# A change to a kernel

A Trainium2 kernel in Tile for eight cores. Each change is traced through the code before it is run; then its result is given, and at the end why.

## The inputs

From the reference program:

~~~python
D_MODEL = 1024
BATCH = 1
SEQ = 512
DEPTH = 2
N_META = 16
GRID_W = 64
N_HEADS = 8
N_KV_HEADS = 2
HEAD_DIM = 128
GQA_GROUP = N_HEADS // N_KV_HEADS
ATTN_WIDTH = N_HEADS * HEAD_DIM
KV_WIDTH = N_KV_HEADS * HEAD_DIM
ROT_HALF = HEAD_DIM // 2
ROPE_THETA = 10000.0
Q_BLOCK = 128
F_GROUPS = 4
F_GROUP_DIM = 128
F_WIDTH = F_GROUPS * F_GROUP_DIM
N_BRANCH = 2
IN_WIDTH = 2 * F_WIDTH + 2 * ATTN_WIDTH + 2 * KV_WIDTH + N_BRANCH * D_MODEL
EPS = 1e-6
kernel_name = "hybrid_fnet_axialgqa_gated_encoder"
_drawn_inputs = setup_float32
def setup_float32(seed: int = 0) -> dict:
    key = jax.random.key(0)
    ks = jax.random.split(key, 12)
    f32 = jnp.float32
    x = jax.random.normal(ks[0], (BATCH, SEQ, D_MODEL), f32)
    meta_tokens = jax.random.normal(ks[1], (N_META, D_MODEL), f32)
    norm_g = 1.0 + 0.02 * jax.random.normal(ks[2], (DEPTH, D_MODEL), f32)
    w_in = jax.random.normal(ks[3], (DEPTH, D_MODEL, IN_WIDTH), f32) * D_MODEL ** -0.5
    b_gate = 0.02 * jax.random.normal(ks[4], (DEPTH, N_BRANCH * D_MODEL), f32)
    q_norm_g = 1.0 + 0.02 * jax.random.normal(ks[5], (DEPTH, HEAD_DIM), f32)
    k_norm_g = 1.0 + 0.02 * jax.random.normal(ks[6], (DEPTH, HEAD_DIM), f32)
    w_fmix = jax.random.normal(ks[7], (DEPTH, F_GROUPS, F_GROUP_DIM, F_GROUP_DIM), f32) * F_GROUP_DIM ** -0.5
    w_fproj = jax.random.normal(ks[8], (DEPTH, F_WIDTH, D_MODEL), f32) * F_WIDTH ** -0.5
    w_aproj = jax.random.normal(ks[9], (DEPTH, ATTN_WIDTH, D_MODEL), f32) * ATTN_WIDTH ** -0.5
    w_out = jax.random.normal(ks[10], (DEPTH, D_MODEL, D_MODEL), f32) * D_MODEL ** -0.5
    return {"x": x, "meta_tokens": meta_tokens, "norm_g": norm_g, "w_in": w_in, "b_gate": b_gate,
            "q_norm_g": q_norm_g, "k_norm_g": k_norm_g, "w_fmix": w_fmix, "w_fproj": w_fproj,
            "w_aproj": w_aproj, "w_out": w_out}
def setup_float32(seed=0):
    import zlib
    import numpy as np
    out = dict(_drawn_inputs(seed))
    spreads = {}
    factors = {'norm_g': 5.81, 'b_gate': 8.0, 'q_norm_g': 8.0, 'k_norm_g': 8.0}
    for name, (base, spread) in spreads.items():
        noise = np.random.default_rng([zlib.crc32(name.encode()), seed]).standard_normal(out[name].shape)
        drawn = base * np.exp(spread * noise) if base else spread * noise
        out[name] = __import__('jax').numpy.asarray(drawn.astype(out[name].dtype))
    for name, factor in factors.items():
        out[name] = (out[name] * factor).astype(out[name].dtype)
    return out
def setup_inputs():
    return {k: jnp.asarray(v).astype(jnp.bfloat16) for k, v in setup_float32(0).items()}
~~~

## The kernel

This version passes the check below.

~~~python
import numpy as np
from concourse import mybir
import concourse.bass as bass
AF = mybir.ActivationFunctionType
ALU = mybir.AluOpType
AX = mybir.AxisListType
fp16 = mybir.dt.float16
bf16 = mybir.dt.bfloat16
f32 = mybir.dt.float32
NC = 8
T = 66
S = 528
KD = 8
EPS = 1e-6
GROUPS = [list(range(8))]
def input_shard_spec():
    eight = ("core_a", "core_b", "hbm")
    return {"x": (None, eight, None), "meta_tokens": (eight, None)}
def _positions():
    ref = np.zeros((NC, T), np.int64)
    for r in range(NC):
        ref[r, :64] = 16 + 64 * r + np.arange(64)
        ref[r, 64:] = 2 * r + np.arange(2)
    return ref
def _constants():
    ref = _positions()
    flat = ref.reshape(-1)
    tok = flat - 16
    row = np.where(tok >= 0, tok // 64, 0).astype(np.float64)
    col = np.where(tok >= 0, tok % 64, 0).astype(np.float64)
    inv = 10000.0 ** (-np.arange(0, 64, 2) / 64.0)
    ang = np.zeros((128, S))
    for d in range(128):
        ang[d] = (row if d < 64 else col) * inv[d % 32]
    full = np.stack([np.cos(ang), np.sin(ang)], axis=1).astype(np.float32)
    own = np.ascontiguousarray(full.reshape(128, 2, NC, T).transpose(0, 2, 1, 3))
    rot = np.zeros((128, 128), np.float16)
    for d in range(128):
        if d % 64 < 32:
            rot[d + 32, d] = -1.0
        else:
            rot[d - 32, d] = 1.0
    ph = 2 * np.pi * ((flat[:, None] * flat[None, :]) % S) / S
    order = np.concatenate([ref[:, :64].reshape(-1), ref[:, 64:].reshape(-1)])
    where = {int(v): i for i, v in enumerate(flat)}
    rows = np.array([where[int(v)] for v in order])
    cm = (np.cos(ph) / np.sqrt(S))[rows].astype(np.float16)
    sm = (np.sin(ph) / np.sqrt(S))[rows].astype(np.float16)
    dd = np.arange(128)
    phd = 2 * np.pi * ((dd[:, None] * dd[None, :]) % 128) / 128
    sc = 0.5 / np.sqrt(128)
    csd = np.zeros((128, 2, 128), np.float16)
    for h in range(2):
        csd[:, h, :64] = np.cos(phd)[:, 64 * h:64 * h + 64] * sc
        csd[:, h, 64:] = -np.sin(phd)[:, 64 * h:64 * h + 64] * sc
    eye = np.eye(128, dtype=np.float16)
    eye_bf = (np.eye(128, dtype=np.uint16) * 0x3F80).view(np.float16)
    pack = np.concatenate([eye_bf, eye, rot, csd.reshape(128, 256)], axis=1)
    return pack, full, own, cm, sm
def kernel(tc, ins, outs):
    nc = tc.nc
    x, meta = ins["x"], ins["meta_tokens"]
    w_in, out = ins["w_in"], outs[0]
    pack_n, full_n, own_n, cm_n, sm_n = _constants()
    pack_d, full_d, own_d = nc.inline_tensor(pack_n, name="pack_c"), nc.inline_tensor(full_n, name="rope_c"), nc.inline_tensor(own_n, name="ropeown_c")
    cm_d, sm_d = nc.inline_tensor(cm_n, name="cm_c"), nc.inline_tensor(sm_n, name="sm_c")
    i32 = mybir.dt.int32
    from contextlib import ExitStack
    with ExitStack() as es:
        wp = es.enter_context(tc.sbuf_pool(name="weights", bufs=1))
        sb = es.enter_context(tc.sbuf_pool(name="work", bufs=1))
        pt_pool = es.enter_context(tc.sbuf_pool(name="prob", bufs=2))
        ps2 = es.enter_context(tc.psum_pool(name="ps2", bufs=2))
        ps1 = es.enter_context(tc.psum_pool(name="ps1", bufs=4))
        def big():
            return ps2.tile([128, 2, 512], f32, name="big")
        def small(shape, dt=f32):
            return ps1.tile(shape, dt, name="small")
        def after(inst, earlier):
            tc.add_manual_dep(inst.ins, earlier.ins.name, mybir.DependencyInfo(mybir.DependencyClass.Sync, mybir.DependencyReason.DATA), reason="order of transfers")
        issued = []
        gate = []
        def dma(out, in_, kb):
            d = nc.sync.dma_start(out=out, in_=in_)
            if gate:
                after(d, gate.pop())
            room = 1024 - kb
            for e, sz in reversed(issued):
                room -= sz
                if room < 0:
                    after(d, e)
                    break
            issued.append((d, kb))
            return d
        pack = wp.tile([128, 640], fp16, name="pack")
        xo = sb.tile([T, 1024], bf16, name="xo")
        dma(xo[0:64, :], x[0], 0)
        dma(xo[64:66, :], meta[:, :], 0)
        vec = sb.tile([24, 128], bf16, name="vec")
        nc.scalar.dma_start(out=vec[0:16, :], in_=ins["norm_g"][:, :].rearrange("l (k p) -> (l k) p", p=128))
        nc.scalar.dma_start(out=pack[:], in_=pack_d[:, :])
        one = sb.tile([128, 1], f32, name="one")
        nc.vector.memset(one[:], 0.0)
        tc.keep_in_program_order(nc.scalar.activation(one[:], one[:], AF.Exp))
        nc.gpsimd.dma_start(out=vec[16:18, :], in_=ins["q_norm_g"][:, :])
        nc.gpsimd.dma_start(out=vec[18:20, :], in_=ins["k_norm_g"][:, :])
        idb = pack[:, 0:128].bitcast(bf16)
        id16, rot = pack[:, 128:256], pack[:, 256:384]
        csd = pack[:, 384:640].rearrange("p (h c) -> p h c", h=2)
        W = [dict(), dict()]
        def load_cols(l, nm, start, n, step=256, tag=None):
            t = wp.tile([128, KD, n], bf16, name=f"{nm}{l}", tag=tag or f"{nm}{l}")
            v = w_in[l][:, bass.ds(start, n)].rearrange("(k p) c -> p k c", p=128)
            st = min(KD, max(1, step * 4 // n))
            for a in range(0, KD, st):
                dma(t[:, a:a + st], v[:, a:a + st], st * n // 4)
            W[l][nm] = t
        def load_rows(l, nm, src, kt, tag=None):
            t = wp.tile([128, kt, 1024], bf16, name=f"{nm}{l}", tag=tag or f"{nm}{l}")
            v = src[l].rearrange("(k p) c -> p k c", p=128)
            for a in range(kt):
                dma(t[:, a:a + 1], v[:, a:a + 1], 256)
            W[l][nm] = t
        load_cols(0, "k", 2048, 256)
        pid = nc.sync.partition_id()
        ropeo = wp.tile([128, 2, T], f32, name="ropeo")
        dma(ropeo[:], own_d[:, bass.ds(pid, 1)].rearrange("p o i t -> p (o i) t"), 66)
        w_q0 = wp.tile([128, KD, 1024], bf16, name="q0", tag="aprojB")
        q0_v = w_in[0][:, 1024:2048].rearrange("(k p) c -> p k c", p=128)
        q0_loads = [dma(w_q0[:, :, 256 * a:256 * a + 256], q0_v[:, :, 256 * a:256 * a + 256], 512) for a in range(4)]
        load_cols(0, "v", 2304, 256)
        vb = ins["b_gate"][:, :].rearrange("l (b r c) -> r (l b) c", b=2, c=128)
        dma(vec[20:24, :], vb[bass.ds(pid, 1)].rearrange("o a c -> (o a) c"), 1)
        cm = wp.tile([128, 4, S], fp16, name="cm")
        sm = wp.tile([128, 4, S], fp16, name="sm")
        cm5 = wp.tile([16, S], fp16, name="cm5")
        sm5 = wp.tile([16, S], fp16, name="sm5")
        rope = wp.tile([128, 2, S], f32, name="rope")
        def load_layer_a(l, part=None):
            if part != 1:
                if l == 1:
                    load_cols(l, "k", 2048, 256)
                    load_cols(l, "v", 2304, 256)
                    load_cols(l, "q", pid * 128 + 1024, 128)
                load_cols(l, "ag", pid * 128 + 2560, 128)
                load_cols(l, "fv", pid * 64, 64)
            if part == 0:
                return
            if l == 0:
                for t, t5, d in ((cm, cm5, cm_d), (sm, sm5, sm_d)):
                    for a in range(2):
                        dma(t[:, 2 * a:2 * a + 2], d[256 * a:256 * a + 256, :].rearrange("(j p) s -> p j s", p=128), 264)
                    dma(t5[:], d[512:528, :], 16)
            load_cols(l, "gf", pid * 128 + 3584, 128)
            load_cols(l, "ga", pid * 128 + 4608, 128)
            load_cols(l, "fg", 512, 512)
            t = wp.tile([128, 4, 128], bf16, name=f"fmix{l}")
            dma(t[:], ins["w_fmix"][l].rearrange("g c d -> c g d"), 128)
            W[l]["fmix"] = t
        def load_layer_b(l):
            load_rows(l, "fproj", ins["w_fproj"], 4, tag="fproj")
            load_rows(l, "aproj", ins["w_aproj"], 8, tag="aproj" + "AB"[l])
            load_rows(l, "wout", ins["w_out"], 8, tag="wout")
        onesd = wp.tile([128, 128], bf16, name="onesd")
        nc.vector.memset(onesd[:], 1.0 / 128)
        onesf = wp.tile([128, 128], f32, name="onesf")
        nc.vector.memset(onesf[:], 1.0 / 128)
        onesn = wp.tile([128, 128], bf16, name="onesn")
        nc.vector.memset(onesn[:], 1.0 / 1024)
        def rsqrt(src, shape, nm, pool, xx=None):
            y = pool.tile(shape, f32, name=nm + "y")
            t = pool.tile(shape, f32, name=nm + "t")
            if xx is None:
                xx = pool.tile(shape, f32, name=nm + "x")
                nc.vector.tensor_scalar(xx[:], src, EPS, None, ALU.add)
            nc.vector.tensor_scalar(y[:].bitcast(i32), xx[:].bitcast(i32), -0.5, 1597463007.0, ALU.mult, ALU.add)
            for _ in range(2):
                nc.vector.tensor_tensor(t[:], y[:], y[:], ALU.mult)
                nc.vector.scalar_tensor_tensor(t[:], t[:], -0.5, xx[:], ALU.mult, ALU.mult)
                nc.vector.scalar_tensor_tensor(y[:], t[:], 1.5, y[:], ALU.add, ALU.mult)
            return y
        def exchange(dst, src, stream=None, behind=None, **kw):
            return exchange_n([(dst, src, kw)], stream, behind)
        def exchange_n(parts, stream=None, behind=None):
            dsts = [p[0] for p in parts]
            with tc.collective(replica_groups=GROUPS, shared_outs=dsts, sems=1, stream=stream) as cc:
                (recv,) = cc.sems
                inc = 0
                for i, (dst, src, kw) in enumerate(parts):
                    inc += cc.remote_dma_broadcast_einops(dst, src, remote_sem=recv, **kw)
                    if i == 0 and behind is not None:
                        after(cc.last_trigger, behind)
                cc.wait_inc(recv, inc, acquire=dsts)
                return cc.last_trigger
        wrm = sb.tile([128, 512], bf16, name="wrm", tag="gsend")
        nc.vector.memset(wrm[:], 0.0)
        def keep_clock(n, cols=512):
            p = big()
            for _ in range(n):
                nc.tensor.matmul(p[:, 0, 0:cols], wrm[:, 0:128], wrm[:, 0:cols], start=True, stop=True)
        keep_clock(11)
        keep_clock(6, 256)
        hp = small([128, KD, T], bf16)
        for k in range(KD):
            nc.tensor.transpose(hp[:, k, :], xo[:, k * 128:(k + 1) * 128], idb[0:T, 0:T])
        vp = small([128, 24], bf16)
        nc.tensor.transpose(vp[:, 0:20], vec[0:20, :], idb[0:20, 0:20])
        vt = wp.tile([128, 24], f32, name="vt")
        nc.vector.tensor_copy(vt[:, 0:20], vp[:, 0:20])
        qg = wp.tile([128, 2], f32, name="qg")
        nc.vector.tensor_scalar(qg[:], vt[:, 16:18], 128.0 ** -0.5, None, ALU.mult)
        kg = vt[:, 18:20]
        bgt = wp.tile([128, 4], f32, name="bgt")
        mask = wp.tile([16, NC], f32, name="mask")
        nc.vector.tensor_reduce(mask[:], id16[0:16, 0:16].rearrange("p (r t) -> p r t", t=2), AX.X, ALU.add)
        h = sb.tile([128, KD, T], f32, name="h0", tag="hA")
        hsrc = hp
        for l in range(2):
            precise = l == 0
            w = W[l]
            ng = vt[:, 8 * l:8 * l + 8]
            hs = sb.tile([128, KD, T], bf16, name="hs")
            hg = sb.tile([128, KD, T], f32, name="hg")
            xh = sb.tile([128, KD, T], fp16, name="xh")
            halves = (slice(0, 4), slice(4, 8))
            for sl in halves:
                nc.vector.tensor_tensor(hg[:, sl], hsrc[:, sl], ng[:, sl].unsqueeze(2).to_broadcast([128, 4, T]), ALU.mult)
            if precise:
                xgh = sb.tile([128, KD, T], bf16, name="xgh")
                xgl = sb.tile([128, KD, T], bf16, name="xgl")
                for sl in halves:
                    nc.scalar.copy(xgh[:, sl], hg[:, sl])
                for sl in halves:
                    nc.vector.tensor_tensor(xgl[:, sl], hg[:, sl], xgh[:, sl], ALU.subtract)
            for sl in halves:
                nc.scalar.activation(hs[:, sl], hsrc[:, sl], AF.Square)
            msp = small([128, T])
            for k in range(KD):
                nc.tensor.matmul(msp[:], onesn[:], hs[:, k, :], start=k == 0, stop=k == KD - 1)
            def normalize():
                rs = rsqrt(msp[:], [128, T], "rs", sb)
                nc.vector.tensor_tensor(xh[:], hg[:], rs[:].unsqueeze(1).to_broadcast([128, KD, T]), ALU.mult)
            if precise:
                e2 = sb.tile([128, T], f32, name="e2")
                nc.vector.tensor_scalar(e2[:], msp[:], EPS, EPS * EPS, ALU.mult, ALU.add)
                e2d = sb.tile([128, 2, 64], f32, name="e2d")
                e2m = sb.tile([128, 8, 2], f32, name="e2m")
            else:
                normalize()
            parts_own = [xgh, xgl] if precise else [xh]
            xa = sb.tile([128, NC, KD, T], fp16, name="xa")
            if not precise:
                exchange(xa[:], xh[:], repeat="R p k t -> S p R k t")
            kps = small([128, 2, T])
            for hd in range(2):
                n = 0
                for src in parts_own:
                    for k in range(KD):
                        nc.tensor.matmul(kps[:, hd, :], w["k"][:, k, hd * 128:hd * 128 + 128], src[:, k, :],
                                         start=n == 0, stop=n == KD * len(parts_own) - 1)
                        n += 1
            def v_proj():
                vps = small([T, 256])
                for k in range(KD):
                    nc.tensor.matmul(vps[:], xh[:, k, :], w["v"][:, k, :], start=k == 0, stop=k == KD - 1)
                for hd in range(2):
                    vsrc = vps[:, hd * 128:hd * 128 + 128].unsqueeze(1).to_broadcast([T, 4, 128])
                    nc.scalar.copy(vsend[:, 4 * hd:4 * hd + 4, :], vsrc)
            sdt = f32 if precise else bf16
            ones_s = onesf if precise else onesd
            kh0 = sb.tile([128, 2, T], fp16, name="kh0")
            nc.scalar.activation(kh0[:], kps[:], AF.Copy, scale=kg[:, l:l + 1])
            ksq = sb.tile([128, 2, T], sdt, name=f"ksq{l}", tag="ksq")
            nc.scalar.activation(ksq[:], kps[:], AF.Square)
            chain = [kh0]
            if precise:
                kl0 = sb.tile([128, 2, T], fp16, name="kl0")
                nc.vector.scalar_tensor_tensor(kl0[:], kps[:], kg[:, l:l + 1], kh0[:], ALU.mult, ALU.subtract)
                chain.append(kl0)
            kt1 = sb.tile([128, 2, T], f32, name="kt1")
            nc.vector.scalar_tensor_tensor(kt1[:], kps[:], kg[:, l:l + 1], ropeo[:, 0:1, :].to_broadcast([128, 2, T]), ALU.mult, ALU.mult)
            kaux = small([128, 2, 2, T])
            nc.tensor.matmul(kaux[:, 0], ones_s[:], ksq[:], start=True, stop=True)
            for i, c in enumerate(chain):
                nc.tensor.matmul(kaux[:, 1], rot, c[:], start=i == 0, stop=i == len(chain) - 1)
            kt2 = sb.tile([128, 2, T], f32, name="kt2")
            nc.vector.tensor_tensor(kt2[:], kaux[:, 1], ropeo[:, 1:2, :].to_broadcast([128, 2, T]), ALU.mult)
            nc.vector.tensor_tensor(kt1[:], kt1[:], kt2[:], ALU.add)
            if precise:
                kx = sb.tile([128, 2, T], f32, name="kx")
                nc.vector.tensor_tensor(kx[:], kaux[:, 0], e2[:].unsqueeze(1).to_broadcast([128, 2, T]), ALU.add)
                krs = rsqrt(None, [128, 2, T], "krs", sb, xx=kx)
            else:
                krs = rsqrt(kaux[:, 0], [128, 2, T], "krs", sb)
            nk = 2 if precise else 1
            kf = sb.tile([128, 2, T], f32, name="kf")
            ksend = sb.tile([128, NC, nk, T], fp16, name=f"ksend{l}", tag="ksend")
            nc.vector.tensor_tensor(kf[:], kt1[:], krs[:], ALU.mult)
            for hd in range(2):
                bsrc = kf[:, hd, :].unsqueeze(1).to_broadcast([128, 4, T])
                nc.scalar.copy(ksend[:, 4 * hd:4 * hd + 4, 0, :], bsrc)
                if precise:
                    nc.vector.tensor_tensor(ksend[:, 4 * hd:4 * hd + 4, 1, :], bsrc, ksend[:, 4 * hd:4 * hd + 4, 0, :], ALU.subtract)
            kT = sb.tile([128, NC, nk, T], fp16, name=f"kT{l}", tag="kT")
            vsend = sb.tile([T, NC, 128], fp16, name="vsend")
            va = sb.tile([128, 4, 128], fp16, name="va")
            v5 = sb.tile([16, 128], fp16, name="v5")
            def send_v():
                exchange_n([(va[:], vsend[0:64], dict(rearrange="R (j p) S f -> S (R p) j f", sizes=dict(j=4, p=16))),
                            (v5[:], vsend[64:66], dict(rearrange="R p S f -> S (R p) f"))], stream="kv")
            exchange(kT[:], ksend[:], rearrange="R p S i t -> S p R i t", stream="kv")
            if not precise:
                v_proj()
                send_v()
            qh = sb.tile([128, S], fp16, name="qh")
            qrs = sb.tile([128, 5], f32, name="qrs")
            if precise:
                qs_ = sb.tile([128, 2, NC, 64], fp16, name="qs_")
                qsm = sb.tile([128, NC, 4], fp16, name="qsm")
                rsend = sb.tile([128, NC, 2], f32, name="rsend")
                nc.vector.tensor_copy(e2d[:], e2[:, 0:64].unsqueeze(1).to_broadcast([128, 2, 64]))
                nc.vector.tensor_copy(e2m[:], e2[:, 64:66].unsqueeze(1).to_broadcast([128, 8, 2]))
                qms = small([128, 2, 9])
                nc.vector.memset(qms[:, 1], 1.0)
                nc.tensor.matmul(qms[:, 0, 8:9], e2d[:].rearrange("p a t -> p (a t)"), onesf[:, 0:1], start=True, stop=True)
                nc.tensor.matmul(qms[0:16, 1, 8:9], e2m[:].rearrange("p a t -> p (a t)"), onesf[:, 0:1], start=True, stop=True)
                for half in range(2):
                    if half == 1:
                        normalize()
                    qp = small([128, 4, T])
                    for i in range(4):
                        n = 0
                        for src in parts_own:
                            for k in range(KD):
                                c = (4 * half + i) * 128
                                nc.tensor.matmul(qp[:, i, :], w_q0[:, k, c:c + 128], src[:, k, :], start=n == 0, stop=n == 2 * KD - 1)
                                n += 1
                    g1 = qg[:, l:l + 1]
                    qh0 = sb.tile([128, 4, T], fp16, name=f"qh0{half}")
                    nc.scalar.activation(qh0[:], qp[:], AF.Copy, scale=g1)
                    ql0 = sb.tile([128, 4, T], fp16, name=f"ql0{half}")
                    nc.vector.scalar_tensor_tensor(ql0[:], qp[:], g1, qh0[:], ALU.mult, ALU.subtract)
                    qsq = sb.tile([128, 4, 2, 64], f32, name=f"qsq{half}")
                    qsqm = sb.tile([128, 4, 8, 2], f32, name=f"qsqm{half}")
                    nc.scalar.activation(qsq[:], qp[:, :, 0:64].unsqueeze(2).to_broadcast([128, 4, 2, 64]), AF.Square)
                    nc.scalar.activation(qsqm[:], qp[:, :, 64:66].unsqueeze(2).to_broadcast([128, 4, 8, 2]), AF.Square)
                    qt1 = sb.tile([128, 4, T], f32, name=f"qt1{half}")
                    nc.vector.scalar_tensor_tensor(qt1[:], qp[:], g1, ropeo[:, 0:1, :].to_broadcast([128, 4, T]), ALU.mult, ALU.mult)
                    qro = small([128, 4, T])
                    nc.tensor.matmul(qro[:], rot, qh0[:], start=True, stop=False)
                    nc.tensor.matmul(qro[:], rot, ql0[:], start=False, stop=True)
                    for i in range(4):
                        hh = 4 * half + i
                        nc.tensor.matmul(qms[:, 0, hh:hh + 1], qsq[:, i].rearrange("p a t -> p (a t)"), onesf[:, 0:1], start=True, stop=True)
                        nc.tensor.matmul(qms[0:16, 1, hh:hh + 1], qsqm[:, i].rearrange("p a t -> p (a t)"), onesf[:, 0:1], start=True, stop=True)
                    qt2 = sb.tile([128, 4, T], f32, name=f"qt2{half}")
                    nc.vector.tensor_tensor(qt2[:], qro[:], ropeo[:, 1:2, :].to_broadcast([128, 4, T]), ALU.mult)
                    nc.vector.tensor_tensor(qt1[:], qt1[:], qt2[:], ALU.add)
                    hd4 = slice(4 * half, 4 * half + 4)
                    nc.scalar.copy(qs_[:, 0, hd4, :], qt1[:, :, 0:64])
                    nc.scalar.copy(qsm[:, hd4, 0:2], qt1[:, :, 64:66])
                    nc.vector.tensor_tensor(qs_[:, 1, hd4, :], qt1[:, :, 0:64], qs_[:, 0, hd4, :], ALU.subtract)
                    nc.vector.tensor_tensor(qsm[:, hd4, 2:4], qt1[:, :, 64:66], qsm[:, hd4, 0:2], ALU.subtract)
                qx = sb.tile([128, 2, NC], f32, name="qx")
                qe = sb.tile([128, 2], f32, name="qe")
                nc.vector.tensor_copy(qe[:].unsqueeze(2), qms[:, :, 8:9])
                nc.vector.tensor_tensor(qx[:], qms[:, :, 0:8], qe[:].unsqueeze(2).to_broadcast([128, 2, NC]), ALU.add)
                qr = rsqrt(None, [128, 2, NC], "qr", sb, xx=qx)
                nc.vector.tensor_copy(rsend[:], qr[:].rearrange("p i r -> p r i"))
                qT = sb.tile([128, 2, NC, 64], fp16, name="qT")
                qTm = sb.tile([128, NC, 4], fp16, name="qTm")
                rsT = sb.tile([128, NC, 2], f32, name="rsT")
                trig = exchange(xa[:], xh[:], stream="side", behind=q0_loads[-1], repeat="R p k t -> S p R k t")
                tq = exchange_n([(qT[:, 0], qs_[:, 0], dict(rearrange="R p S t -> S p R t")),
                            (qT[:, 1], qs_[:, 1], dict(rearrange="R p S t -> S p R t")),
                            (qTm[:], qsm[:], dict(rearrange="R p S i -> S p R i")),
                            (rsT[:], rsend[:], dict(rearrange="R p S i -> S p R i"))])
                v_proj()
                send_v()
                nc.scalar.copy(h[:], hp[:])
                gate.append(trig)
                load_layer_a(0, 0)
                gate.append(tq)
                load_layer_a(0, 1)
                load_layer_b(0)
                dma(rope[:], full_d[:, :, :], 528)
                load_layer_a(1)
                load_layer_b(1)
                for e in range(2):
                    ps = slice(64 * e, 64 * e + 64)
                    nc.vector.tensor_copy(qrs[ps, 0:4], rsT[ps].rearrange("p (j e) i -> p e i j", e=2)[:, e, 0])
                mk = sb.tile([16, NC], f32, name="mk")
                nc.vector.tensor_tensor(mk[:], rsT[0:16, :, 1], mask[:], ALU.mult)
                nc.vector.tensor_reduce(qrs[0:16, 4:5], mk[:], AX.X, ALU.add)
                qm_ = sb.tile([128, 2, NC, 2], fp16, name="qm_")
                nc.vector.tensor_copy(qm_[:].rearrange("p i r t -> p r i t"), qTm[:].rearrange("p r (i t) -> p r i t", i=2))
                qtile = lambda i, j: qT[:, i, 2 * j:2 * j + 2, :].rearrange("p r t -> p (r t)") if j < 4 else qm_[:, i].rearrange("p r t -> p (r t)")
            def f_gate():
                fgp = small([128, 4, T])
                for c in range(4):
                    for k in range(KD):
                        nc.tensor.matmul(fgp[:, c, :], w["fg"][:, k, c * 128:c * 128 + 128], xh[:, k, :], start=k == 0, stop=k == KD - 1)
                fth = sb.tile([128, 4, T], f32, name="fth")
                nc.scalar.activation(fth[:], fgp[:], AF.Tanh, scale=0.5)
                sfg = sb.tile([128, 4, T], f32, name="sfg")
                nc.vector.scalar_tensor_tensor(sfg[:], fth[:], 1.0, fgp[:], ALU.add, ALU.mult)
                return sfg
            def mixing():
                mm = sb.tile([128, NC, 128], fp16, name="mm")
                for half in range(2):
                    mp = small([128, 4, 128])
                    for i in range(4):
                        r = half * 4 + i
                        nc.tensor.matmul(mp[:, i, :], csd[:, r % 2, :], w["fmix"][:, r // 2, :], start=True, stop=True)
                    nc.scalar.copy(mm[:, half * 4:half * 4 + 4, :], mp[:])
                return mm
            def project(wt):
                res = []
                for a in range(2):
                    p = small([128, 264])
                    for k in range(KD):
                        nc.tensor.matmul(p[:].rearrange("p (r t) -> p r t", r=4), wt[:, k, :], xa[:, 4 * a:4 * a + 4, k, :], start=k == 0, stop=k == KD - 1)
                    res.append(p)
                return res
            keep = {}
            def fill_own():
                keep["sfg"] = f_gate()
                keep["mm"] = mixing()
            if not precise:
                fill_own()
                qp2 = project(w["q"])
                g1 = qg[:, l:l + 1]
                qsq = sb.tile([128, S], bf16, name="qsqb")
                qh0 = sb.tile([128, S], fp16, name="qh0b")
                qt1 = sb.tile([128, S], f32, name="qt1b")
                qt2 = sb.tile([128, S], f32, name="qt2b")
                qms = small([128, 5])
                nc.vector.memset(qms[:, 4:5], 1.0)
                for a, qp in enumerate(qp2):
                    cs = slice(264 * a, 264 * a + 264)
                    by = lambda v: v.rearrange("p (r t) -> p r t", r=4)
                    nc.scalar.activation(qh0[:, cs], qp[:], AF.Copy, scale=g1)
                    nc.vector.scalar_tensor_tensor(qt1[:, cs], qp[:], g1, rope[:, 0, cs], ALU.mult, ALU.mult)
                    nc.scalar.activation(by(qsq[:, 256 * a:256 * a + 256]), by(qp[:])[:, :, 0:64], AF.Square)
                    nc.scalar.activation(by(qsq[:, 512 + 8 * a:520 + 8 * a]), by(qp[:])[:, :, 64:66], AF.Square)
                    qro = small([128, 264])
                    nc.tensor.matmul(qro[:], rot, qh0[:, cs], start=True, stop=True)
                    nc.vector.tensor_tensor(qt2[:, cs], qro[:], rope[:, 1, cs], ALU.mult)
                    nc.vector.tensor_tensor(by(qh[:, 256 * a:256 * a + 256]), by(qt1[:, cs])[:, :, 0:64], by(qt2[:, cs])[:, :, 0:64], ALU.add)
                for j in range(4):
                    nc.tensor.matmul(qms[:, j:j + 1], qsq[:, 128 * j:128 * j + 128], onesd[:, 0:1], start=True, stop=True)
                qrs_ = rsqrt(qms[:], [128, 5], "qrs", sb)
                nc.vector.tensor_copy(qrs[:], qrs_[:])
                qtile = lambda i, j: qh[:, 128 * j:128 * j + 128]
            sag = sb.tile([128, NC, T], f32, name="sag")
            u = sb.tile([128, 5, 64], fp16, name="u")
            gsend = sb.tile([128, NC, 2, T], fp16, name="gsend")
            gr = sb.tile([128, NC, 2, T], fp16, name="gr")
            pqr = sb.tile([128, NC, T], fp16, name="pqr")
            def fill_ag():
                ath = sb.tile([128, S], f32, name="ath")
                for a, p in enumerate(project(w["ag"])):
                    cs = slice(264 * a, 264 * a + 264)
                    nc.scalar.activation(ath[:, cs], p[:], AF.Tanh, scale=0.5)
                    nc.vector.scalar_tensor_tensor(sag[:, 4 * a:4 * a + 4, :].rearrange("p r t -> p (r t)"), ath[:, cs], 1.0, p[:], ALU.add, ALU.mult)
            def fill_fval():
                xm = sb.tile([128, KD, NC, 2], fp16, name="xm")
                nc.vector.tensor_copy(xm[:].rearrange("p k r t -> p r k t"), xa[:, :, :, 64:66])
                fvp = small([128, 5, 64])
                for i in range(4):
                    for k in range(KD):
                        for e in range(2):
                            nc.tensor.matmul(fvp[64 * e:64 * e + 64, i, :], xa[:, 2 * i + e, k, 0:64], w["fv"][:, k, :], start=k == 0, stop=k == KD - 1)
                for k in range(KD):
                    nc.tensor.matmul(fvp[0:16, 4, :], xm[:, k].rearrange("p r t -> p (r t)"), w["fv"][:, k, :], start=k == 0, stop=k == KD - 1)
                nc.scalar.copy(u[:, 0:4, :], fvp[:, 0:4, :])
                nc.scalar.copy(u[0:16, 4, :], fvp[0:16, 4, :])
            def fill_dft():
                pq = sb.tile([128, NC, T], fp16, name="pq")
                for a in range(2):
                    pqp = small([128, 264])
                    for j in range(5):
                        n = 128 if j < 4 else 16
                        for half, (m4, m5) in enumerate(((cm, cm5), (sm, sm5))):
                            mvt = m4[:, j, a * 264:a * 264 + 264] if j < 4 else m5[:, a * 264:a * 264 + 264]
                            nc.tensor.matmul(pqp[64 * half:64 * half + 64, :], u[0:n, j, :], mvt, start=j == 0, stop=j == 4)
                    nc.scalar.copy(pq[:, 4 * a:4 * a + 4, :].rearrange("p r t -> p (r t)"), pqp[:])
                exchange(pqr[:], pq[:], stream="side", rearrange="R p S t -> S p R t")
            def fill_gate(b):
                if b == 0 and l == 0:
                    vp2 = small([128, 24], bf16)
                    nc.tensor.transpose(vp2[:], vec[:], idb[0:24, 0:24])
                    nc.vector.tensor_scalar(bgt[:], vp2[:, 20:24], 0.5, None, ALU.mult)
                for a, p in enumerate(project(w[("gf", "ga")[b]])):
                    nc.scalar.activation(gsend[:, 4 * a:4 * a + 4, b, :], p[:].rearrange("p (r t) -> p r t", r=4), AF.Tanh,
                                         scale=0.5, bias=bgt[:, 2 * l + b:2 * l + b + 1])
            og = sb.tile([128, NC, T], fp16, name="og")
            if l == 1:
                nc.gpsimd.memset(og[:, :, 64:66], 0.0)
            tiles = [128, 128, 128, 128, 16]
            def scores(j):
                n = tiles[j]
                sp = big()
                spf = sp[:].rearrange("p a c -> p (a c)")
                terms = [(0, 0)] + ([(1, 0), (0, 1)] if precise else [])
                pieces = [(256 + 256 * a, lambda ki, a=a: kT[:, :, ki, 32 * a:32 * a + 32].rearrange("p r (j t) -> p j r t", j=2), 256) for a in range(2)]
                pieces.append((768, lambda ki: kT[:, :, ki, 64:66], 16))
                for at, mvf, wd in pieces:
                    for i, (qi, ki) in enumerate(terms):
                        o = spf[0:n, at:at + wd]
                        o = o.rearrange("p (j r t) -> p j r t", j=2, r=NC) if wd == 256 else o.rearrange("p (r t) -> p r t", r=NC)
                        nc.tensor.matmul(o, qtile(qi, j), mvf(ki), start=i == 0, stop=i == len(terms) - 1)
                return spf
            def probs(j, spf):
                n = tiles[j]
                sv = spf[0:n, 256:784]
                nm = pt_pool.tile([128, 1], f32, name="nm")
                nc.vector.tensor_reduce(nm[0:n], sv, AX.X, ALU.max, negate=True)
                nb = pt_pool.tile([128, 1], f32, name="nb")
                nc.vector.tensor_tensor(nb[0:n], nm[0:n], qrs[0:n, j:j + 1], ALU.mult)
                pr = pt_pool.tile([128, S], fp16, name="pr")
                sm_ = pt_pool.tile([128, 1], f32, name="sm_")
                nc.scalar.activation(pr[0:n], sv, AF.Exp, bias=nb[0:n], scale=qrs[0:n, j:j + 1], accum_out=sm_[0:n])
                rc = pt_pool.tile([128, 1], f32, name="rc")
                nc.vector.reciprocal(rc[0:n], sm_[0:n])
                nc.vector.tensor_scalar(pr[0:n], pr[0:n], rc[0:n], 0.5, ALU.mult, ALU.mult)
                return pr
            def transposes(j, pr):
                n = tiles[j]
                ptp = small([128, 5, 128], fp16)
                for kj, kn in enumerate(tiles):
                    nc.tensor.transpose(ptp[0:kn, kj, 0:n], pr[0:n, 128 * kj:128 * kj + kn], id16[0:n, 0:n])
                return ptp
            def values(j, ptp):
                n = tiles[j]
                pt = pt_pool.tile([128, 5, 128], fp16, name="pt")
                nc.scalar.copy(pt[:, 0:4, 0:n], ptp[:, 0:4, 0:n])
                nc.vector.tensor_copy(pt[0:16, 4, 0:n], ptp[0:16, 4, 0:n])
                op = small([128, 128])
                for kj, kn in enumerate(tiles):
                    lhs = va[:, kj, :] if kj < 4 else v5[:, :]
                    nc.tensor.matmul(op[:, 0:n], lhs, pt[0:kn, kj, 0:n], start=kj == 0, stop=kj == 4)
                dst = (slice(2 * j, 2 * j + 2), slice(0, 64)) if j < 4 else (slice(0, 8), slice(64, 66))
                nr = 2 if j < 4 else NC
                nc.vector.tensor_tensor(og[:, dst[0], dst[1]], op[:, 0:n].rearrange("p (r t) -> p r t", r=nr), sag[:, dst[0], dst[1]], ALU.mult)
            if l == 0:
                order = [4, 0, 1, 2, 3]
                fills = [fill_dft, lambda: fill_gate(0), lambda: fill_gate(1), fill_own, None]
                fill_ag()
                fill_fval()
            else:
                order = [0, 1, 2, 3]
                fill_ag()
                fills = [fill_fval, fill_dft, lambda: fill_gate(0), lambda: fill_gate(1)]
            nxt = probs(order[0], scores(order[0]))
            for i, j in enumerate(order):
                pr = nxt
                last = i + 1 == len(order)
                if not last:
                    sp_n = scores(order[i + 1])
                ptp = transposes(j, pr)
                if not last:
                    nxt = probs(order[i + 1], sp_n)
                if fills[i]:
                    fills[i]()
                values(j, ptp)
            exchange(gr[:], gsend[:], stream="side", rearrange="R p S b t -> S p R b t")
            ogr = sb.tile([128, NC, T], fp16, name="ogr")
            exchange(ogr[:], og[:], rearrange="R p S t -> S p R t")
            sfg, mm = keep["sfg"], keep["mm"]
            yp = small([128, 4, T])
            for g in range(4):
                for i in range(2):
                    nc.tensor.matmul(yp[:, g, :], mm[:, 2 * g + i, :], pqr[:, 2 * g + i, :], start=i == 0, stop=i == 1)
            fm = sb.tile([128, 4, T], fp16, name="fm")
            nc.vector.tensor_tensor(fm[:], yp[:], sfg[:], ALU.mult)
            def own_project(wt, src, kt, half):
                p = small([128, 4, T])
                for i in range(4):
                    c = half * 4 + i
                    for k in range(kt):
                        nc.tensor.matmul(p[:, i, :], wt[:, k, c * 128:c * 128 + 128], src[:, k, :], start=k == 0, stop=k == kt - 1)
                return p
            mt1 = sb.tile([128, KD, T], f32, name="mt1", tag="hg")
            mt2 = sb.tile([128, KD, T], f32, name="mt2", tag="xf")
            m = sb.tile([128, KD, T], fp16, name="m")
            for half in range(2):
                s4 = slice(4 * half, 4 * half + 4)
                yf = own_project(w["fproj"], fm, 4, half)
                nc.vector.scalar_tensor_tensor(mt1[:, s4], gr[:, s4, 0, :], 1.0, yf[:], ALU.add, ALU.mult)
            for half in range(2):
                s4 = slice(4 * half, 4 * half + 4)
                ya = own_project(w["aproj"], ogr, 8, half)
                nc.vector.scalar_tensor_tensor(mt2[:, s4], gr[:, s4, 1, :], 1.0, ya[:], ALU.add, ALU.mult)
                nc.vector.tensor_tensor(m[:, s4], mt1[:, s4], mt2[:, s4], ALU.add)
            if l == 0:
                hn = sb.tile([128, KD, T], f32, name="h1", tag="hB")
                for half in range(2):
                    s4 = slice(4 * half, 4 * half + 4)
                    dl = own_project(w["wout"], m, 8, half)
                    nc.vector.scalar_tensor_tensor(hn[:, s4], dl[:], 0.5, h[:, s4], ALU.mult, ALU.add)
                h = hsrc = hn
        hb = sb.tile([128, KD, T], bf16, name="hb", tag="hA")
        fa = wp.tile([64, 2, NC, 512], bf16, name="fa", tag="aprojA")
        fo = sb.tile([64, 2, 512], bf16, name="fo", tag="xh")
        for half in range(2):
            s4 = slice(4 * half, 4 * half + 4)
            dl = own_project(w["wout"], m, 8, half)
            nc.vector.scalar_tensor_tensor(hb[:, s4], dl[:], 0.5, h[:, s4], ALU.mult, ALU.add)
            p = small([64, 4, 128], bf16)
            for k in range(4):
                nc.tensor.transpose(p[:, k, :], hb[:, half * 4 + k, 0:64], idb[:])
            nc.scalar.copy(fo[:, half, :], p[:].rearrange("p k c -> p (k c)"))
            exchange(fa[:, half], fo[:, half], stream=("side", None)[half], repeat="R p c -> S p R c")
            nc.sync.dma_start(out=out[0].rearrange("(r p) (s c) -> s p r c", p=64, s=2)[half], in_=fa[:, half])
~~~

## The check

Each version is built for the chip and then run in the instruction-level simulator with its race detector on. The run must end, and the outputs must be finite and agree with the reference within bounds. A version can fail by a data race, a semaphore race, a deadlock, NaN or inf, wrong values, a read of memory that it has not written, or a refusal by the build. The simulator fills memory that was never written with NaN and refuses most reads of bytes that still belong to an earlier tile. Tile gives a tile its slot at its first write; tiles of one tag take their slots in the order in which the code first writes them, while other ready work may be reordered; a deadlock over slots is found when the kernel is built.

## Change 1, to the kernel above

~~~diff
--- before.py
+++ after.py
@@ -96,14 +96,15 @@
         xo = sb.tile([T, 1024], bf16, name="xo")
         dma(xo[0:64, :], x[0], 0)
         dma(xo[64:66, :], meta[:, :], 0)
-        vec = sb.tile([24, 128], bf16, name="vec")
+        vec = sb.tile([16, 128], bf16, name="vec")
+        vec2 = sb.tile([8, 128], bf16, name="vec2")
         nc.scalar.dma_start(out=vec[0:16, :], in_=ins["norm_g"][:, :].rearrange("l (k p) -> (l k) p", p=128))
         nc.scalar.dma_start(out=pack[:], in_=pack_d[:, :])
         one = sb.tile([128, 1], f32, name="one")
         nc.vector.memset(one[:], 0.0)
         tc.keep_in_program_order(nc.scalar.activation(one[:], one[:], AF.Exp))
-        nc.gpsimd.dma_start(out=vec[16:18, :], in_=ins["q_norm_g"][:, :])
-        nc.gpsimd.dma_start(out=vec[18:20, :], in_=ins["k_norm_g"][:, :])
+        nc.gpsimd.dma_start(out=vec2[0:2, :], in_=ins["q_norm_g"][:, :])
+        nc.gpsimd.dma_start(out=vec2[2:4, :], in_=ins["k_norm_g"][:, :])
         idb = pack[:, 0:128].bitcast(bf16)
         id16, rot = pack[:, 128:256], pack[:, 256:384]
         csd = pack[:, 384:640].rearrange("p (h c) -> p h c", h=2)
@@ -130,7 +131,7 @@
         q0_loads = [dma(w_q0[:, :, 256 * a:256 * a + 256], q0_v[:, :, 256 * a:256 * a + 256], 512) for a in range(4)]
         load_cols(0, "v", 2304, 256)
         vb = ins["b_gate"][:, :].rearrange("l (b r c) -> r (l b) c", b=2, c=128)
-        dma(vec[20:24, :], vb[bass.ds(pid, 1)].rearrange("o a c -> (o a) c"), 1)
+        dma(vec2[4:8, :], vb[bass.ds(pid, 1)].rearrange("o a c -> (o a) c"), 1)
         cm = wp.tile([128, 4, S], fp16, name="cm")
         sm = wp.tile([128, 4, S], fp16, name="sm")
         cm5 = wp.tile([16, S], fp16, name="cm5")
@@ -200,16 +201,24 @@
                 nc.tensor.matmul(p[:, 0, 0:cols], wrm[:, 0:128], wrm[:, 0:cols], start=True, stop=True)
         keep_clock(11)
         keep_clock(6, 256)
-        hp = small([128, KD, T], bf16)
+        start = big()
+        hp = start[:, 0].bitcast(bf16)[:, 0:KD * T].rearrange("p (k t) -> p k t", k=KD)
+        vp = start[:, 0].bitcast(bf16)[:, 576:592]
+        nc.tensor.transpose(vp, vec[:], idb[0:16, 0:16])
+        vt = wp.tile([128, 16], f32, name="vt")
+        nc.vector.tensor_copy(vt[:], vp)
         for k in range(KD):
             nc.tensor.transpose(hp[:, k, :], xo[:, k * 128:(k + 1) * 128], idb[0:T, 0:T])
-        vp = small([128, 24], bf16)
-        nc.tensor.transpose(vp[:, 0:20], vec[0:20, :], idb[0:20, 0:20])
-        vt = wp.tile([128, 24], f32, name="vt")
-        nc.vector.tensor_copy(vt[:, 0:20], vp[:, 0:20])
+        keep_clock(4, 256)
+        rotf = wp.tile([128, 128], f32, name="rotf")
+        nc.gpsimd.tensor_copy(rotf[:], rot)
+        vp2 = start[:, 0].bitcast(bf16)[:, 600:604]
+        nc.tensor.transpose(vp2, vec2[0:4, :], idb[0:4, 0:4])
+        vt2 = wp.tile([128, 4], f32, name="vt2")
+        nc.vector.tensor_copy(vt2[:], vp2)
         qg = wp.tile([128, 2], f32, name="qg")
-        nc.vector.tensor_scalar(qg[:], vt[:, 16:18], 128.0 ** -0.5, None, ALU.mult)
-        kg = vt[:, 18:20]
+        nc.vector.tensor_scalar(qg[:], vt2[:, 0:2], 128.0 ** -0.5, None, ALU.mult)
+        kg = vt2[:, 2:4]
         bgt = wp.tile([128, 4], f32, name="bgt")
         mask = wp.tile([16, NC], f32, name="mask")
         nc.vector.tensor_reduce(mask[:], id16[0:16, 0:16].rearrange("p (r t) -> p r t", t=2), AX.X, ALU.add)
@@ -234,15 +243,15 @@
                     nc.vector.tensor_tensor(xgl[:, sl], hg[:, sl], xgh[:, sl], ALU.subtract)
             for sl in halves:
                 nc.scalar.activation(hs[:, sl], hsrc[:, sl], AF.Square)
-            msp = small([128, T])
+            msp = start[:, 1, 0:T] if precise else small([128, T])[:]
             for k in range(KD):
-                nc.tensor.matmul(msp[:], onesn[:], hs[:, k, :], start=k == 0, stop=k == KD - 1)
+                nc.tensor.matmul(msp, onesn[:], hs[:, k, :], start=k == 0, stop=k == KD - 1)
             def normalize():
-                rs = rsqrt(msp[:], [128, T], "rs", sb)
+                rs = rsqrt(msp, [128, T], "rs", sb)
                 nc.vector.tensor_tensor(xh[:], hg[:], rs[:].unsqueeze(1).to_broadcast([128, KD, T]), ALU.mult)
             if precise:
                 e2 = sb.tile([128, T], f32, name="e2")
-                nc.vector.tensor_scalar(e2[:], msp[:], EPS, EPS * EPS, ALU.mult, ALU.add)
+                nc.vector.tensor_scalar(e2[:], msp, EPS, EPS * EPS, ALU.mult, ALU.add)
                 e2d = sb.tile([128, 2, 64], f32, name="e2d")
                 e2m = sb.tile([128, 8, 2], f32, name="e2m")
             else:
@@ -268,21 +277,15 @@
                     nc.scalar.copy(vsend[:, 4 * hd:4 * hd + 4, :], vsrc)
             sdt = f32 if precise else bf16
             ones_s = onesf if precise else onesd
-            kh0 = sb.tile([128, 2, T], fp16, name="kh0")
+            kh0 = sb.tile([128, 2, T], f32 if precise else fp16, name=f"kh0{l}", tag="kh0")
             nc.scalar.activation(kh0[:], kps[:], AF.Copy, scale=kg[:, l:l + 1])
             ksq = sb.tile([128, 2, T], sdt, name=f"ksq{l}", tag="ksq")
             nc.scalar.activation(ksq[:], kps[:], AF.Square)
-            chain = [kh0]
-            if precise:
-                kl0 = sb.tile([128, 2, T], fp16, name="kl0")
-                nc.vector.scalar_tensor_tensor(kl0[:], kps[:], kg[:, l:l + 1], kh0[:], ALU.mult, ALU.subtract)
-                chain.append(kl0)
             kt1 = sb.tile([128, 2, T], f32, name="kt1")
             nc.vector.scalar_tensor_tensor(kt1[:], kps[:], kg[:, l:l + 1], ropeo[:, 0:1, :].to_broadcast([128, 2, T]), ALU.mult, ALU.mult)
             kaux = small([128, 2, 2, T])
             nc.tensor.matmul(kaux[:, 0], ones_s[:], ksq[:], start=True, stop=True)
-            for i, c in enumerate(chain):
-                nc.tensor.matmul(kaux[:, 1], rot, c[:], start=i == 0, stop=i == len(chain) - 1)
+            nc.tensor.matmul(kaux[:, 1], rotf[:] if precise else rot, kh0[:], start=True, stop=True)
             kt2 = sb.tile([128, 2, T], f32, name="kt2")
             nc.vector.tensor_tensor(kt2[:], kaux[:, 1], ropeo[:, 1:2, :].to_broadcast([128, 2, T]), ALU.mult)
             nc.vector.tensor_tensor(kt1[:], kt1[:], kt2[:], ALU.add)
@@ -323,9 +326,9 @@
                 qms = small([128, 2, 9])
                 nc.vector.memset(qms[:, 1], 1.0)
                 nc.tensor.matmul(qms[:, 0, 8:9], e2d[:].rearrange("p a t -> p (a t)"), onesf[:, 0:1], start=True, stop=True)
-                nc.tensor.matmul(qms[0:16, 1, 8:9], e2m[:].rearrange("p a t -> p (a t)"), onesf[:, 0:1], start=True, stop=True)
+                qsqms = []
                 for half in range(2):
-                    if half == 1:
+                    if half == 0:
                         normalize()
                     qp = small([128, 4, T])
                     for i in range(4):
@@ -336,23 +339,24 @@
                                 nc.tensor.matmul(qp[:, i, :], w_q0[:, k, c:c + 128], src[:, k, :], start=n == 0, stop=n == 2 * KD - 1)
                                 n += 1
                     g1 = qg[:, l:l + 1]
-                    qh0 = sb.tile([128, 4, T], fp16, name=f"qh0{half}")
+                    qh0 = sb.tile([128, 4, T], f32, name=f"qh0{half}")
                     nc.scalar.activation(qh0[:], qp[:], AF.Copy, scale=g1)
-                    ql0 = sb.tile([128, 4, T], fp16, name=f"ql0{half}")
-                    nc.vector.scalar_tensor_tensor(ql0[:], qp[:], g1, qh0[:], ALU.mult, ALU.subtract)
                     qsq = sb.tile([128, 4, 2, 64], f32, name=f"qsq{half}")
                     qsqm = sb.tile([128, 4, 8, 2], f32, name=f"qsqm{half}")
+                    qro = small([128, 4, T])
+                    nc.tensor.matmul(qro[:], rotf[:], qh0[:], start=True, stop=True)
                     nc.scalar.activation(qsq[:], qp[:, :, 0:64].unsqueeze(2).to_broadcast([128, 4, 2, 64]), AF.Square)
                     nc.scalar.activation(qsqm[:], qp[:, :, 64:66].unsqueeze(2).to_broadcast([128, 4, 8, 2]), AF.Square)
                     qt1 = sb.tile([128, 4, T], f32, name=f"qt1{half}")
-                    nc.vector.scalar_tensor_tensor(qt1[:], qp[:], g1, ropeo[:, 0:1, :].to_broadcast([128, 4, T]), ALU.mult, ALU.mult)
-                    qro = small([128, 4, T])
-                    nc.tensor.matmul(qro[:], rot, qh0[:], start=True, stop=False)
-                    nc.tensor.matmul(qro[:], rot, ql0[:], start=False, stop=True)
+                    nc.vector.tensor_tensor(qt1[:], qh0[:], ropeo[:, 0:1, :].to_broadcast([128, 4, T]), ALU.mult)
                     for i in range(4):
                         hh = 4 * half + i
                         nc.tensor.matmul(qms[:, 0, hh:hh + 1], qsq[:, i].rearrange("p a t -> p (a t)"), onesf[:, 0:1], start=True, stop=True)
-                        nc.tensor.matmul(qms[0:16, 1, hh:hh + 1], qsqm[:, i].rearrange("p a t -> p (a t)"), onesf[:, 0:1], start=True, stop=True)
+                    qsqms.append(qsqm)
+                    if half == 1:
+                        for hh in range(8):
+                            nc.tensor.matmul(qms[0:16, 1, hh:hh + 1], qsqms[hh // 4][:, hh % 4].rearrange("p a t -> p (a t)"), onesf[:, 0:1], start=True, stop=True)
+                        nc.tensor.matmul(qms[0:16, 1, 8:9], e2m[:].rearrange("p a t -> p (a t)"), onesf[:, 0:1], start=True, stop=True)
                     qt2 = sb.tile([128, 4, T], f32, name=f"qt2{half}")
                     nc.vector.tensor_tensor(qt2[:], qro[:], ropeo[:, 1:2, :].to_broadcast([128, 4, T]), ALU.mult)
                     nc.vector.tensor_tensor(qt1[:], qt1[:], qt2[:], ALU.add)
@@ -377,7 +381,7 @@
                             (rsT[:], rsend[:], dict(rearrange="R p S i -> S p R i"))])
                 v_proj()
                 send_v()
-                nc.scalar.copy(h[:], hp[:])
+                nc.scalar.copy(h[:], hp)
                 gate.append(trig)
                 load_layer_a(0, 0)
                 gate.append(tq)
@@ -488,9 +492,9 @@
                 exchange(pqr[:], pq[:], stream="side", rearrange="R p S t -> S p R t")
             def fill_gate(b):
                 if b == 0 and l == 0:
-                    vp2 = small([128, 24], bf16)
-                    nc.tensor.transpose(vp2[:], vec[:], idb[0:24, 0:24])
-                    nc.vector.tensor_scalar(bgt[:], vp2[:, 20:24], 0.5, None, ALU.mult)
+                    vp3 = small([128, 8], bf16)
+                    nc.tensor.transpose(vp3[:], vec2[:], idb[0:8, 0:8])
+                    nc.vector.tensor_scalar(bgt[:], vp3[:, 4:8], 0.5, None, ALU.mult)
                 for a, p in enumerate(project(w[("gf", "ga")[b]])):
                     nc.scalar.activation(gsend[:, 4 * a:4 * a + 4, b, :], p[:].rearrange("p (r t) -> p r t", r=4), AF.Tanh,
                                          scale=0.5, bias=bgt[:, 2 * l + b:2 * l + b + 1])
~~~

### Trace

1. The hunks, in the diff's order.
 - `vec` shrinks to [16, 128]. A new SBUF tile `vec2` [8, 128] bf16 takes the q and k gains in rows 0:4 and the gate bias in rows 4:8.
 - `hp`, `vp` and `vp2` become bf16 views of bank 0 of `start = big()`. `vt` is [128, 16] and `vt2` is [128, 4]. A `keep_clock(4, 256)` and an fp32 tile `rotf` in `wp` are added.
 - `msp` in layer 0 becomes `start[:, 1, 0:T]`, in bank 1.
 - `kh0` is fp32 in layer 0, `kl0` goes, and one rotation matmul remains.
 - `normalize()` moves to half 0. `qh0` is fp32, `ql0` goes, and the 16-row `qms` matmuls move to the end of half 1.
 - `h` copies from the view `hp`. `vp3` replaces the old 24-column transpose.

2. Do the views of bank 0 overlap? A bank is 512 fp32, or 1024 bf16. `hp` covers 0..527, `vp` 576..591 and `vp2` 600..603, so they are disjoint. Slice k of `hp` starts at 132k bytes, a multiple of 4, with even length 66. `vp` starts at byte 1152 with 16 elements, and `vp2` at 1200 with 4. The Trainium skill's PSUM page says a 2-byte transpose writes aligned word pairs, and every run here is even and word-aligned, so each element lands in its place. A transpose also clears the bank's bits, but nothing accumulates in bank 0. Whether a size-changing `bitcast` is accepted is not shown by the printed lines, which otherwise keep the element size.

3. `msp` accumulates eight matmuls with `start=k == 0` in bank 1. No other matmul writes that bank of `start`, because `keep_clock(4, 256)` takes its own `big()`. The group keeps its bits.

4. Slots of `big`, bufs=2: the two first clocks take both, `start` follows the first one's release, and the third clock follows the second's. The fifth tile is the first `scores`. The last readers of `start` are `normalize()` and `nc.scalar.copy(h[:], hp)`, both written before it and depending on nothing from it. No cycle forms.

5. Slots of `small`, bufs=4: layer 0 writes kps, kaux, qms, qp, qro, qp, qro, vps. Only `qms` lives across both halves. In half 1, qms, qp and qro fill three slots. `hp` and `msp` no longer hold any, so pressure falls.

6. Who writes `vec2` before its reads? The two gpsimd transfers write rows 0:2 and 2:4 before `transpose(vp2, vec2[0:4, :], ...)`. The sync transfer writes 4:8 before `transpose(vp3[:], vec2[:], ...)`. `vp3[:, 4:8]` holds the four bias columns, and `bgt` takes them as before. `vt` covers both layers with columns 0:8 and 8:16. `kg` and `qg` read `vt2` columns 2:4 and 0:2, matching the transfer order.

7. `rotf` is a GpSimd copy from SBUF to SBUF, so it touches no PSUM. It is fp32 against fp32 `kh0` or `qh0`. In layer 1 the pair is fp16 `rot` and fp16 `kh0`. The output widths are 132 and 264 fp32, inside one bank. The rotation of the unsplit fp32 value equals the former high plus low sum up to the fp16 rounding of the low part. `qt1 = qh0 * cos` has the same value as `(qp * g1) * cos`.

8. `qms`: columns 0..8 of plane 0 are written over 128 partitions (8 first, then 0..3 and 4..7). Plane 1 is memset to 1.0, then rows 0:16 get columns 0..7 from `qsqms[hh // 4]` and column 8 from `e2m`. The names `qsqm0` and `qsqm1` are separate tags, so both survive to half 1. Each matmul starts and stops its own column. `qx` then reads written data only.

9. `normalize()` at half 0 reads `msp` after the eight matmuls. `xh` is next read by the exchange and `v_proj`, both later. `wrm` shares the tag `gsend`, and its last reader is still before the first gate write.

10. SBUF space: the large tiles already come near the limit, so bytes per partition are added, each tile rounded to 32 B.
 - `wp`: pack 1280, k 8192, ropeo 544, aprojB 16384, v 8192, cm and sm 8448, cm5 and sm5 2112, rope 4224, q1 2048, ag 4096, fv 2048, gf and ga 8192, fg 16384, fmix 2048, fproj 8192, aprojA 16384, wout 16384, ones 1024. That is 126176. Then vt 64, vt2 32, rotf 512, qg, bgt and mask 96 give 126880.
 - `sb`, opening and keys: xo 2048, vec and vec2 512, one 32, gsend 2112, hA 2112, hs 1056, hg 2112, xh 2048 (through `fo`), xgh and xgl 2112, rs 864, e2, e2d and e2m 864, xa 8448, kh0 544, ksq 544, kt1 and kt2 1088, kx 544, krs 1632, kf 544, ksend and kT 4224, vsend, va and v5 3328. That is 36768.
 - `sb`, queries: qh and qrs 1088, qs_, qsm and rsend 2176, qh0 2112, qsq and qsqm 4608, qt1 and qt2 4224, qx, qe and qr 224, qT, qTm and rsT 2176, mk and qm_ 96. Running total 53472.
 - `sb`, rest: fth and sfg 2112, mm 2048, the four layer-1 query tiles 6336, qrs_ 96, sag 2112, u 640, gr 2112, pqr 1056, ath 2112, xm 256, pq 1056, og and ogr 2112, fm 544, xf 2112, m 1056, hB 2112. Total 81344.
 - `prob`, two slots of 128 + 1056 + 1280: 4928.
 - Sum: 213152.

11. The Trainium skill's SBUF page gives 224 KiB less 16 KiB of descriptor scratch, about 208 KiB, or 212992 bytes. The new total is 160 bytes above it. Does the same sum admit the passing kernel? Taking away `rotf` 512 and `vec2` 256, with `vt` plus `vt2` equal to the old `vt` at 96, and putting back 32 for the `kh0`/`kl0` pair and 64 for `qh0`/`ql0`, gives 212480. That is 512 bytes inside the limit, so the sum agrees with the passing version. Without rounding, the new total would be 212500 and would fit, so the result turns on the 32-byte rounding of small tiles.

12. Weighing: the order, slot, bank and value questions all close. The one that stays open is space. `rotf` and `vec2` add 768 bytes against 96 saved, where 512 were free. An allocation failure would be met at the build, before anything runs. The excess is narrow and the usable limit is stated only as approximate, so the forecast is a refusal for lack of space, held with limited confidence. If it passes, the riskiest new access is the bf16 view of `start`, closed by the disjoint ranges of step 2.

Verdict before the run: the build refuses it (chance of passing: 46 in 100).

### Result

The version was refused by the build.

~~~text
ValueError: Not enough space for pool "prob" with 4.8125 kb per partition, max_allocated=0 in MemoryType.SB. There was 4.5 kb per partition left
Pool allocated at kernel.py:84
~~~

## Trying a fix

Steps 10 to 12 found it: pool "prob" needs 4.8125 kb, 4.5 kb is left, so 320 bytes are missing, against step 11's 160. `rotf` adds 512. Its last reader is half 1's `qro` matmul, long before `fm`'s first write, so it can live in that 544-byte slot.

~~~diff
--- before.py
+++ after.py
@@ -211,5 +211,5 @@
             nc.tensor.transpose(hp[:, k, :], xo[:, k * 128:(k + 1) * 128], idb[0:T, 0:T])
         keep_clock(4, 256)
-        rotf = wp.tile([128, 128], f32, name="rotf")
+        rotf = sb.tile([128, 128], f32, name="rotf", tag="fm")
         nc.gpsimd.tensor_copy(rotf[:], rot)
         vp2 = start[:, 0].bitcast(bf16)[:, 600:604]
~~~

The slot of `fm` stays 544 bytes, so 512 bytes return and 5120 are left for 4928, a margin of 192. The write of `fm` in layer 0 waits only for the rotation matmuls, which need nothing from `fm`, so no cycle forms. The remaining risk is a fault hidden by the refusal: the bf16 view of `start`, the moved `normalize()`, or an order around bank 0. Steps 2 to 9 count against those. Chance of passing: 87 in 100.

The patched version passed the check.

The run confirms that moving `rotf` into the `fm` slot makes `prob` fit and that no hidden fault follows in the simulator; it was not run on a chip. The patch cures the fault for the check and keeps the whole change. It gives up no overlap: `fm` needs `pqr`, which is made with `cm`, and the load of `cm` is gated on `tq`, the last trigger of the exchange that sends the queries of both halves. "Waits only for the rotation matmuls" holds for the slot; the write also waits for `yp` and `sfg`.

## Why change 1 failed

The slots of all SBUF pools open together, each as large as the largest tile of its tag, must fit in one partition, and a pool is refused when less is left than its slots need. The rule comes from the message; the sizes come from the code, with the 32-byte rounding of tiles. `rotf` and `vec2`, less the 96 bytes saved, grow the kernel by 672, so the passing kernel had 352 to spare, and that margin protected it.

On a chip. The build refuses this version, so no program exists and nothing reaches a chip.

The trace in hindsight. The forecast was right. Steps 10 and 11 decided it: the tile sums recount to 126880, 81344 and 4928, the last matching the message exactly.

Step 11 is false in "The new total is 160 bytes above it": the excess is 320. Its "512 bytes inside the limit", repeated in step 12 as "where 512 were free", should be 352. The missing 160 bytes belong to no printed tile, or to a usable limit below 212992; the limit rested on the page's approximate figure.

The refusal settles the doubt of step 12 about space. The `bitcast` doubt of step 2 is settled by the patched version, which keeps those views and passes.

To carry over. When a change adds or enlarges tiles in a kernel whose SBUF is nearly full, add up every tag in bytes with its 32-byte rounding, count the largest tile of each tag once per slot, and treat a computed margin of a few hundred bytes as unsafe, since 160 bytes here are explained neither by the printed tiles nor by the page's approximate limit.
